# A change to a kernel

A Trainium2 kernel in raw Bass. Each change is traced through the code before it is run; then its result is given, and at the end why.

## The inputs

From the reference program:

~~~python
D_MODEL = 1024
BATCH = 1
SEQ = 256
DEPTH = 2
N_MIXERS = 2
ROPE_THETA = 500000.0
ROT_DIM = 16
Q_BLOCK = 128
NORM_EPS = 1e-6
NEG_INF = -1e30
DA_HEAD_DIM = 64
DA_V_DIM = 2 * DA_HEAD_DIM
DA_HEADS = D_MODEL // DA_V_DIM
NSA_HEAD_DIM = 64
NSA_HEADS = D_MODEL // NSA_HEAD_DIM
NSA_KV_GROUPS = 2
NSA_HEADS_PER_GROUP = NSA_HEADS // NSA_KV_GROUPS
NSA_CMP_BLOCK = 32
NSA_CMP_STRIDE = 16
NSA_CMP_HIDDEN = 4 * NSA_HEAD_DIM
NSA_SEL_BLOCK = 64
NSA_TOP_N = 16
NSA_WINDOW = 512
NSA_FORCE = 1e4
NSA_IN_DIM = NSA_HEADS * NSA_HEAD_DIM + 6 * NSA_KV_GROUPS * NSA_HEAD_DIM + 3 * NSA_HEADS
MOE_GROUPS = 4
MOE_EXPERTS_PER_GROUP = 8
MOE_EXPERTS = MOE_GROUPS * MOE_EXPERTS_PER_GROUP
MOE_TOP_K = 2
MOE_HIDDEN = D_MODEL // 4
GRID_W = 64
ROPE_THETA_2 = 10000.0
EPS = 1e-6
PLE_DIM = 256
MLA_HEADS = 8
MLA_Q_LORA = 256
MLA_KV_LORA = 128
MLA_NOPE = 64
MLA_ROPE = 32
MLA_V = 64
GLA_HEADS = 4
GLA_DK = 64
GLA_DV = 128
GLA_GATE_RANK = 16
GLA_GATE_NORM = 16.0
GLA_CHUNK = 64
def setup_inputs(seed=0):
    out = dict(first_inputs(seed))
    for name, value in second_inputs(seed + 1).items():
        if name != "x":
            out[name + "_2"] = value
    return out
def setup_inputs(seed=0):
    import zlib
    import numpy as np
    out = dict(_drawn_inputs(seed))
    spreads = {}
    factors = {'diff_lambda': 6.576,
     'diff_subln_g': 3.99,
     'nsa_cmp_pos': 8.0,
     'nsa_cmp_b1': 8.0,
     'moe_b_group': 8.0,
     'moe_b_expert': 6.658,
     'mla_q_norm_2': 8.0,
     'mla_kv_norm_2': 8.0,
     'gla_gate_w_fwd_2': 4.258,
     'gla_gate_b_fwd_2': 8.0,
     'gla_gate_w_bwd_2': 4.289,
     'gla_gate_b_bwd_2': 8.0,
     'gla_norm_2': 8.0,
     'gqa_q_norm_2': 8.0,
     'gqa_k_norm_2': 8.0,
     'ple_gate_b_2': 8.0}
    for name, (base, spread) in spreads.items():
        noise = np.random.default_rng([zlib.crc32(name.encode()), seed]).standard_normal(out[name].shape)
        drawn = base * np.exp(spread * noise) if base else spread * noise
        out[name] = __import__('jax').numpy.asarray(drawn.astype(out[name].dtype))
    for name, factor in factors.items():
        out[name] = (out[name] * factor).astype(out[name].dtype)
    return out
~~~

## The kernel

This version passes the check below. Parts that the changes do not touch are left out, as marked.

~~~python
import itertools
import math
from contextlib import ExitStack
import numpy as np
import concourse.bass as bass
from concourse import mybir
F32 = mybir.dt.float32
BF16 = mybir.dt.bfloat16
I32 = mybir.dt.int32
U32 = mybir.dt.uint32
ALU = mybir.AluOpType
ACT = mybir.ActivationFunctionType
AX = mybir.AxisListType.X
P = 128
T = 256
TT = T // P
D = 1024
C = D // P
# ... lines 19 to 37 left out
E2_GROUPS = E2 // 4
# ... lines 39 to 55 left out
ADA_FIRST = 2
ADA_STEP = {"diff": (0, 1, 2, 3, 5), "nsa": (1, 5, 9)}
ADA_X = {"diff": 0, "nsa": 6}
ADA_ROUTER = {0: 5, 1: 9}
# ... lines 60 to 121 left out
def program(nc, A, out):
    ctx = ExitStack()
    with ctx:
        sems = {}
        def S(name):
            if name not in sems:
                sems[name] = ctx.enter_context(nc.semaphore(name))
            return sems[name]
        def sb(name, shape, dt=F32):
            return ctx.enter_context(nc.sbuf_tensor(name, shape, dt))
        ps = ctx.enter_context(nc.psum_tensor("ps", [P, 8, 512], F32))
# ... lines 133 to 162 left out
        rt = sb("rt", [P, 1100])
# ... lines 164 to 167 left out
        Dg, DAg = Dp[:, :, 0:P], Dp[:, :, P:2 * P]
# ... lines 169 to 181 left out
        ident = K("ident")
# ... lines 183 to 208 left out
        sq = kT[:, :, :].rearrange("p c t -> p (c t)")
        rowsA = qT[:, 0:2, :].rearrange("p c t -> p (c t)")[:, 0:3 * P].rearrange("p (a n) -> p a n", a=3)
        posi = yT[:, 2, :].bitcast(I32)
# ... lines 212 to 219 stand in the diff
        vtok = vt[:, :].rearrange("p (a n) -> p a n", a=TT)
        tail_rows = [tiles(qT, 0, 4), tiles(qT, 4, 4)]
        ada_rows01 = ptb[:, 0, :]
# ... lines 223 to 238 left out
        n_slot = [4 * ADA_FIRST]
        ada_slots = [4 * p for p in range(ADA_FIRST)]
# ... lines 241 to 400 left out
        for tt in range(TT):
# ... lines 402 to 460 left out
        span = {a: range(ph[a], ph[b]) for a, b in zip(phases, phases[1:])}
# ... lines 462 to 477 left out
        def tok_bank(tt):
            return 2 + 4 * tt
# ... lines 480 to 503 left out
        def await_need(eng, need):
            name, value = evacuated(need[1]) if need[0] == "job" else need
            eng.wait_ge(S(name), value)
# ... lines 507 to 594 left out
        for k, xs in st_span.items():
            for i, x in enumerate(xs):
# ... lines 597 to 602 left out
                if x["last"] and (at := i) in ADA_STEP.get(k, ()):
                    a = ADA_X[k] + ADA_STEP[k].index(at)
                    o_user["ada", a] = len(users)
# ... lines 606 to 617 left out
        gE = [[vt[:, 0:512], vt[:, 512:1024], vt[:, 1024:1536]], [rt[:, 0:512], rt[:, 512:1024], scr[:, 0:512]]]
# ... lines 619 to 627 left out
        def rtv(first, n, parts=P, **kw):
            v = rt[0:parts, first:first + n]
            return v.rearrange("p (a n) -> p a n", **kw) if kw else v
        rt_lg = rtv(0, 72, a=TT)
        rt_g8, rt_m8, rt_oh4 = rtv(72, 16, a=TT), rtv(88, 16, a=TT), rtv(104, 8, a=TT)
# ... lines 633 to 639 stand in the diff
        rt_new, rt_count = rtv(700, E1_PLACES, 1), rtv(750, E1_PLACES, 1)
        def rt_sel(n):
            return rtv(368, TT * n, a=TT)
# ... lines 643 to 654 left out
        def _(sp):
            for tt in range(TT):
                sp.dma_start(sq[:, 1024 * tt:1024 * tt + 1024], A["x"][0, P * tt:P * tt + P, :]).then_inc(S("x_in"), 16)
            def load(n, dst, src, wait=True):
                if n >= RING:
                    sp.wait_ge(S("slot_used"), n - RING + 1)
                sp.dma_start(dst, src).then_inc(S(f"slot{n % RING}"), 16)
# ... lines 662 to 668 left out
            def late(dst, src):
                sp.dma_start(dst, src).then_inc(S("late_params"), 16)
# ... lines 671 to 695 left out
            def load_experts1(m):
# ... lines 697 to 699 left out
                def fixed(s):
                    n, (w, j) = n0 + s, divmod(s, 4)
                    sp.wait_ge(S("slot_used"), n - RING + 1)
                    sp.dma_start(ring[:, n % RING, :], srcs[w][m, E1_FIXED[j]]).then_inc(S(f"slot{n % RING}"), 16)
                def block_at(g, j):
                    q = E1_LATER * j + g - 1
                    return (sp.value_load(ids[0:1, 0, q:q + 1], min_val=0, max_val=E1 - 1),
                            sp.value_load(ids[0:1, 1, q:q + 1], min_val=0, max_val=1))
                def routed(g, s, e, on):
                    n, w = n0 + 12 * g + s, s // 4
                    sp.wait_ge(S("slot_used"), n - RING + 1)
                    sp.dma_start(ring[:, n % RING, :], srcs[w][m, e], cond=on > 0).then_inc(S(f"slot{n % RING}"), 16)
                for s in range(12):
                    fixed(s)
                sp.wait_ge(S("ids_ready"), m + 1)
# ... lines 715 to 718 left out
            def load_experts2(l):
# ... lines 720 to 731 left out
                def load_guests(gs):
                    for g in gs:
                        at = 0
                        for piece in guests[g]:
                            n = piece.shape[-1]
                            sp.dma_start(piece, rows(0, GUESTS[g])[:, at:at + n]).then_inc(S(f"guest{g}"), 16)
# ... lines 738 to 740 left out
                sp.wait_ge(S("att_go"), 3 + l)
                load_guests(range(0, 3))
# ... lines 743 to 749 stand in the diff
                expert_slots(0, range(12 + len(GUESTS), 24))
                load_jobs(span[f"gate{l}"][1:2])
                expert_slots(0, range(24, 32))
                load_jobs(span[f"gate{l}"][2:4])
                expert_slots(0, range(32, 48))
                for i in range(1, E2_GROUPS):
                    expert_slots(i, range(48))
            load_ada(range(ADA_FIRST))
            load_jobs(span["diff"][:2])
            sp.dma_start(cst[:, N_FIRST:N_CST], A["consts"][:, N_FIRST:N_CST]).then_inc(S("consts_rest"), 16)
            load_jobs(span["diff"][2:4])
            for l in range(2):
                sp.dma_start(yT[:, 4 * l:4 * l + 2, :], A["p_2"][l, 0].rearrange("(a p) n -> p a n", p=P))\
                    .then_inc(S("p_in"), 16)
            load_jobs(span["diff"][4:])
            load_late()
            load_ada(range(ADA_FIRST, ADA_FIRST + 5))
            load_jobs("diff_out")
            load_ada([ADA_FIRST + ADA_ROUTER[0]])
            load_experts1(0)
            load_jobs("nsa")
            load_ada(range(ADA_FIRST + 6, ADA_FIRST + 9))
            load_jobs("nsa_out")
            load_ada([ADA_FIRST + ADA_ROUTER[1]])
# ... lines 774 to 782 left out
            for n, (tt, h) in enumerate(itertools.product(range(TT), range(2))):
                sp.wait_ge(S("out_ready"), n + 1)
                sp.dma_start(out[0, P * tt:P * tt + P, 512 * h:512 * h + 512], h_tok[:, tt, 512 * h:512 * h + 512])\
                    .then_inc(S("stored"), 16)
            sp.wait_ge(S("stored"), 16 * 2 * TT)
        @block.tensor
        def _(pe):
# ... lines 790 to 792 left out
            def tr(dst, src, k=P):
                return nc.tensor.transpose(dst, src, ident[0:k, 0:k])
            def project(js):
                for j in js:
                    jb = jobs[j]
                    chunked = jb["need"] and jb["need"][0] == "h_ready"
                    if isinstance(jb["need"], tuple) and not chunked:
                        pe.wait_ge(S(jb["need"][0]), jb["need"][1])
                    if jb["new"]:
                        slot_in(jb["slot"])
                    if jb["bank"] == GATE_BANK:
                        if jobs[j - 1]["bank"] == GATE_BANK:
                            await_need(pe, ("job", j - 1))
                    elif j >= 2:
                        await_need(pe, ("job", j - 2))
                    if chunked and jb["bank"] == GATE_BANK:
                        pe.wait_ge(S("xn_ready"), 4 * scaled(jb["need"][1]))
                    for x, grp in enumerate(jb["mm"](slot_view(jb["slot"], jb["k"], jb["cols"]), jb["bank"])):
                        for i, (o, l, r, *flags) in enumerate(grp):
                            if chunked and x == 0:
                                name, value = h_chunk(jb["need"][1] - 1, i)
                                pe.wait_ge(S(name), value)
                            start, stop = flags or (i == 0, i == len(grp) - 1)
                            last = mmul(o, l, r, start=start, stop=stop)
                    last.then_inc(S(finished(j)[0]), 1)
                    after(j)
# ... lines 819 to 851 left out
            def pn_spread(i):
# ... lines 853 to 856 left out
                for c in range(n // T):
                    for tt in range(TT):
                        for h in range(w):
                            at, m = pn_columns(i, c, tt).start + h, P // w
                            last = mmul(ps[m * h:m * h + m, 5 + i % 2, T * c + P * tt:T * c + P * tt + P],
                                        pn[:, at:at + 1].to_broadcast([P, m]), ident, start=True, stop=True)
# ... lines 863 to 879 left out
            def idle_products(bank, count):
                for _ in range(count):
                    mmul(ps[:, bank, 0:T], K("ones"), cst[:, 0:T], start=True, stop=True)
            def norm(n):
# ... lines 884 to 889 left out
                if n:
                    idle_products(7, 8)
            def turn_pair(n, a):
                pe.wait_ge(S(x_pair(n, a)[0]), x_pair(n, a)[1])
# ... lines 894 to 901 stand in the diff
                        last = mmul(ps[:, 4, 64 * tt:64 * tt + N_LOGITS[m]], xT[:, k, P * tt:P * tt + P],
                                    wr[m][:, k, :], start=(k == 0 and tt == 0), stop=(k == C - 1),
# ... lines 904 to 906 left out
            def router_rows(m, bank, c0):
                for k in range(C):
                    last = mmul(ps[:, bank, c0:c0 + N_LOGITS[m]], gain_of(2 * m + 1, k)[1].to_broadcast([P, P]),
# ... lines 910 to 917 left out
                else:
                    for k in range(C):
                        last = mmul(ps[:, bank, c0 + 16:c0 + 32], gain_of(2 * m + 1, k)[0].to_broadcast([P, P]),
                                    wr[m][:, k, :], start=(k == 0), stop=(k == C - 1))
                last.then_inc(S("row_mm"), 1)
            def norm_router(n, out, fill=()):
                m = n // 2
                for a in range(4):
                    project([span[out][a]])
# ... lines 927 to 931 left out
                        turn_pair(n, a - 1)
                        logits(m, a - 1)
# ... lines 934 to 941 stand in the diff
                    for j in range(4):
                        last = mmul(dst[32 * j:32 * j + 32, :], cpad[:, k, :], ada_view(n)[:, k % 2, T * j:T * j + T],
                                    start=(k == 0), stop=(k == C - 1))
                    if k % 2:
                        last.then_inc(S("slot_used"), 1)
# ... lines 947 to 950 left out
            def ada_other(x):
                ada_part(ADA_FIRST + x, ps[:, o_bank(o_user["ada", x]), 0:T])
            def ada_columns(xs, banks):
                pe.wait_ge(S("ada_evac"), 1 + xs[-1] + 1)
                for i, x in enumerate(xs):
                    for h in range(2):
                        last = tr(ps[:, banks[i // 2], T * (i % 2) + P * h:T * (i % 2) + P * h + P],
                                  ada_rows[x][:, P * h:P * h + P])
                last.then_inc(S("modT_mm"), 1)
            def attention(name):
                xs = st_span[name]
                ada = ADA_STEP.get(name, ())
                def scores(x):
# ... lines 964 to 966 left out
                    if x["causal"]:
                        for u, (q, k, _) in enumerate(x["pairs"]):
                            mmul(ps[:, b + u, 0:P], q[:, 0:P], k[:, 0:P], start=True, stop=False, skip_group_check=True)
                        for u, (q, k, _) in enumerate(x["pairs"]):
# ... lines 971 to 975 left out
                    else:
                        for tt in range(TT):
                            for u, (q, k, _) in enumerate(x["pairs"]):
# ... lines 979 to 996 left out
                def values(x):
# ... lines 998 to 1017 left out
                    else:
                        for i in range(2):
                            for u, r in enumerate(x["rows"]):
# ... lines 1021 to 1025 left out
                if name == "nsa":
                    pe.wait_ge(S("vt_ready"), 2)
                    for tt in range(TT):
                        for g in range(2):
                            last = tr(ps[:, 7, T * tt + P * g:T * tt + P * g + P], sc_rows[:, g, P * tt:P * tt + P])
                    last.then_inc(S("sc_mm"), 1)
                scores(xs[1])
                for i, x in enumerate(xs):
# ... lines 1034 to 1036 left out
                    if name == "nsa" and i == 1:
                        pe.wait_ge(S("pc_ready"), 1)
                        b = o_bank(o_user["pc"])
                        for g in range(2):
                            for tt in range(TT):
                                last = tr(ps[:, b, T * g + P * tt:T * g + P * tt + P],
                                          PC[:, tt, 8 * g:8 * g + 8, :].rearrange("p h n -> p (h n)"))
                        last.then_inc(S("pct_mm"), 1)
                    if i >= 1:
                        values(xs[i - 1])
                        if i - 1 in ada:
                            ada_other(ADA_X[name] + ada.index(i - 1))
                values(xs[-1])
            def rank_of(sel, n, m):
                pe.wait_ge(S("sel_ready"), m + 1)
                mmul(ps[:, 5, 0:n], K("before"), sel[:, 0, :], start=True, stop=True)
# ... lines 1053 to 1087 stand in the diff
                last.then_inc(S("sel_mm"), 1)
                rank_of(rt_sel(E2), E2, m).then_inc(S("rank_mm"), 1)
                idle_products(4, 1)
# ... lines 1091 to 1097 left out
            def experts1(m):
# ... lines 1099 to 1143 left out
                def hidden_T(g):
                    pe.wait_ge(S("e1_hid"), g0 + g + 1)
                    for c in range(2):
                        last = tr(ps[:, 6, P * c:P * c + P], hid[:, c:ff:2])
# ... lines 1148 to 1163 left out
                for g in range(E1_GROUPS):
                    gate_up(g)
                    if g == 0:
                        pe.wait_ge(S("Lw_ready"), m + 1)
                        for a in range(4):
                            for tt in range(TT):
                                o0 = T * (a % 2) + P * tt
                                last = mmul(ps[:, 2 + a // 2, o0:o0 + P], Lw[:, a, tt:tt + 1].to_broadcast([P, P]), ident,
# ... lines 1172 to 1181 left out
            def experts2(m):
                l = m - 2
                def slot_of(i, s):
                    if i == 0 and s in GUESTS:
                        g = GUESTS.index(s)
                        pe.wait_ge(S(f"guest{g}"), 16 * len(guests[g]) * (l + 1))
# ... lines 1188 to 1193 stand in the diff
                            pe.wait_ge(S("xg_ready"), 2 * (E2_GROUPS * l + i) + kk // 2 + 1)
                        for a in range(2):
                            s = 8 * kk + 4 * a
                            w = [slot_of(i, s + j) for j in range(4)]
                            for k2, h, j in itertools.product(range(2), range(2), range(4)):
                                k = 2 * kk + k2
                                last = mmul(ps[32 * j:32 * j + 32, 2 * a + h, :], xg[:, k, 32 * j:32 * j + 32],
# ... lines 1201 to 1206 stand in the diff
                    for which, name in enumerate(("ln2_g_2", "ln2_b_2")):
                        if which:
                            pe.wait_ge(S("tail_rows"), 1)
                        for c in range(C):
                            last = mmul(ps[:, 4 + c // 4, P * (c % 4):P * (c % 4) + P],
                                        col(name, C + c).to_broadcast([P, P]), ident, start=True, stop=True)
                        last.then_inc(S("tail_mm"), 1)
                def last_residual():
                    for tt in range(TT):
                        for c in range(C):
                            mmul(ps[:, 2 * tt + c // 4, P * (c % 4):P * (c % 4) + P], xT[:, c, P * tt:P * tt + P], ident,
# ... lines 1218 to 1224 left out
                def down(i):
                    for kk in range(4):
                        if final(l, i) and kk >= 2:
                            if kk == 2:
                                pe.wait_ge(S("tail_rows"), 2)
                            idle_products(4, 10)
# ... lines 1231 to 1237 left out
                pe.wait_ge(S("tok_ready"), m + 1)
                pe.wait_ge(S("D_ready"), E2_GROUPS * l + 1)
                gather()
# ... lines 1241 to 1257 stand in the diff
                    for c in range(C):
                        last = tr(ps[:, 4 + c // 4, P * (c % 4):P * (c % 4) + P], hid2[:, c:E2_FF:C])
                    last.then_inc(S("hT_mm"), 1)
                    if i == 0:
                        project(span[f"gate{l}"][3:])
                    pe.wait_ge(S("hidT_ready"), n)
                    if i + 1 < E2_GROUPS:
                        pe.wait_ge(S("D_ready"), n + 1)
                        gather()
                    if i == 0:
                        await_need(pe, ("job", span[f"gate{l}"][-1]))
# ... lines 1269 to 1276 left out
                    for c in range(C):
                        if c % 4 == 0:
                            pe.wait_ge(S(f"Y_ready{c // 4}"), n)
                        b = c // 2 if i < E2_GROUPS - 1 else last_bank(c // 2)
                        last = mmul(ps[:, b, T * (c % 2):T * (c % 2) + T], Yg2[:, P * c:P * c + P], Cg[:, :],
                                    start=True, stop=True)
                        if i == E2_GROUPS - 1 and c % 2:
                            last.then_inc(S("y_pair"), 1)
                    if i < E2_GROUPS - 1:
# ... lines 1286 to 1459 left out
        def _(act):
            func = nc.scalar.activation
            chain = [0]
            def link(ins):
                chain[0] += 1
                ins.then_inc(S("act_chain"), 1)
                act.wait_ge(S("act_chain"), chain[0])
            def ada_row(x, bank):
                act.wait_ge(S("slot_used"), ada_slot(ADA_FIRST + x, 3) + 1)
                func(ada_rows[x], ps[:, bank, 0:T], ACT.Copy).then_inc(S("ada_evac"), 1)
            def evacuate(js):
                for j in js:
                    if jobs[j]["eng"] == "act":
                        act.wait_ge(S(finished(j)[0]), finished(j)[1])
                        jobs[j]["evac"](jobs[j]["bank"]).then_inc(S("proj_evac"), 1)
            def squares(n):
                for a in range(4):
                    name, value = ("xc_ready", 2 * (n - 6) + a + 1) if n >= 5 else x_pair(n, a)
                    act.wait_ge(S(name), value)
# ... lines 1479 to 1482 left out
            def gain(n):
                if n == 0:
                    act.wait_ge(S("gain_ready"), 1)
                dst = hT if n < 4 else xT
# ... lines 1487 to 1520 left out
            def attention(name):
                xs = st_span[name]
                ada = ADA_STEP.get(name, ())
                def exps(x):
# ... lines 1525 to 1528 left out
                    for tt, cols in enumerate([slice(0, P), slice(P, P + T)] if x["causal"] else
# ... lines 1530 to 1547 left out
                def after(i):
                    if i in ada:
                        x = ADA_X[name] + ada.index(i)
                        ada_row(x, o_user["ada", x] % 2)
                for i, x in enumerate(xs):
# ... lines 1553 to 1566 left out
                move(xs[-1])
                after(len(xs) - 3)
                after(len(xs) - 2)
# ... lines 1570 to 1576 stand in the diff
                    last = func(*rows, ACT.Copy, scale=rstd[:, tt:tt + 1])
                else:
                    last = func(*rows, ACT.Identity, scale=rstd[:, tt:tt + 1], bias=away[:, tt:tt + 1])
                if tt == 1:
                    last.then_inc(S("tok_ready"), 1)
            def root(m):
                func(misc[:, 54:55], eps_col, ACT.Sqrt)
                act.wait_ge(S("max_ready"), 2 * m + 1)
                func(rstd, mean_var[:, :, 1], ACT.Sqrt, bias=eps_col).then_inc(S("sum_ready"), 1)
                func(misc[:, 57:58], eps_col, ACT.Exp)
            def route1(m):
# ... lines 1588 to 1594 left out
                act.wait_ge(S("v10_ready"), m + 1)
                func(rt_c[:, 6:8], rt_c[:, 4:6], ACT.Exp).then_inc(S("e1_ready"), 1)
                tokens(m, 1)
# ... lines 1598 to 1613 stand in the diff
                    act.wait_ge(S("e1_xg_mm"), x0 + half + 1)
                    for c in range(4):
                        by, add = gathered_gain(m, 4 * half + c)
# ... lines 1617 to 1642 left out
            def experts2(m):
# ... lines 1644 to 1652 left out
                gathered(E2_GROUPS * l + 1)
                for i in range(E2_GROUPS):
                    n = E2_GROUPS * l + i + 1
                    act.wait_ge(S("C_mm"), n)
# ... lines 1657 to 1690 left out
            def param(dst, src):
                act.dma_start(dst, src).then_inc(S("params"), 16)
# ... lines 1693 to 1710 left out
            act.dma_start(posi, A["positions"].to_broadcast([P, T])).then_inc(S("others"), 16)
# ... lines 1712 to 1726 left out
            act.wait_ge(S("slot_used"), 4 * ADA_FIRST)
# ... lines 1728 to 1780 left out
            evacuate(span["odd"][0:1])
            for s in range(6):
                pn_square(8 + s)
                evacuate(span["odd"][s + 1:s + 2])
                pn_roots(2 + s)
            evacuate(span["odd"][7:])
# ... lines 1787 to 1791 left out
            func(rstd, mean_var[:, :, 1], ACT.Sqrt, bias=eps_col).then_inc(S("std_ready"), 1)
        @block.vector
        def _(dve):
            V = nc.vector
            chain = [0]
            def link(ins):
                chain[0] += 1
                ins.then_inc(S("dve_chain"), 1)
                dve.wait_ge(S("dve_chain"), chain[0])
            def pairs(dst, by, op):
                for a in range(4):
                    b = by.rearrange("p (o t) -> p o t", o=1).to_broadcast([P, 2, T])
                    yield V.tensor_tensor(dst[:, 2 * a:2 * a + 2, :], xT[:, 2 * a:2 * a + 2, :], b, op)
# ... lines 1805 to 1816 left out
            def normalise_x(n):
                dve.wait_ge(S("rstd_mm"), n // 2 - 1)
                for ins in pairs(xT, ps[:, 7, 0:T], ALU.mult):
                    last = ins
                link(last)
                for ins in pairs(xT, ps[:, 7, T:2 * T], ALU.add):
# ... lines 1823 to 1835 stand in the diff
                squares = mean_var[:, :, 1]
                if m < 2:
                    link(V.tensor_tensor(away, mean_var[:, :, 0], mean_var[:, :, 0], ALU.mult))
                    V.tensor_tensor(squares, away, squares, ALU.add).then_inc(S("max_ready"), 1)
                else:
                    V.tensor_scalar(away, mean_var[:, :, 0], -1.0, None, ALU.mult).then_inc(S("max_ready"), 1)
                dve.wait_ge(S("sum_ready"), 2 * m + 1)
                ins = V.reciprocal(rstd, rstd)
                if m >= 2:
                    link(ins)
                    ins = V.tensor_tensor(away, away, rstd, ALU.mult)
                ins.then_inc(S("rstd_ready"), 1)
                dve.wait_ge(S("rstd_ready"), m + 1)
            def logits(m):
                n = N_LOGITS[m]
                dve.wait_ge(S("logits"), m + 1)
                for tt in range(TT):
                    last = V.scalar_tensor_tensor(rt_lg[:, tt, 0:n], ps[:, 4, 64 * tt:64 * tt + n], rstd[:, tt:tt + 1],
                                                  router_row[m], ALU.mult, ALU.add)
                link(last)
            def router_weights(m, bank=4, c0=128):
# ... lines 1857 to 1861 left out
                link(V.tensor_tensor(wr[m][:, :, :], wr[m][:, :, :],
                                     by.rearrange("p (k o) -> p k o", o=1).to_broadcast([P, C, N_LOGITS[m]]), ALU.mult))
                if m >= 2:
                    mean = rt_t8b[:, 0:E2]
                    link(V.tensor_scalar(mean, ps[:, bank, c0 + 16:c0 + 32], 1.0 / D, None, ALU.mult))
                    link(V.tensor_tensor(wr[m][:, :, :], wr[m][:, :, :],
                                         mean.rearrange("p (o n) -> p o n", o=1).to_broadcast([P, C, E2]), ALU.subtract))
            def gain(n):
                dst = hT if n < 4 else xT
                dve.wait_ge(S("xn_ready"), 4 * scaled(n) + 4)
                for c in range(GAIN_ACT, C):
                    by, add = gain_of(n, c)
                    if add is None:
                        last = V.tensor_scalar(dst[:, c, :], dst[:, c, :], by, None, ALU.mult)
                    else:
                        last = V.tensor_scalar(dst[:, c, :], dst[:, c, :], by, add, ALU.mult, ALU.add)
# ... lines 1878 to 1920 left out
            def attention(name, compress=None, weigh=None):
# ... lines 1922 to 1932 left out
                def normalise(x):
# ... lines 1934 to 1936 left out
                    if x["kind"] == "diff":
                        link(V.tensor_tensor(r[:, 1:4:2], r[:, 1:4:2], coef[:, 0:2], ALU.mult))
                        for tt, cols in enumerate((slice(0, P), slice(P, P + T))):
                            last = V.tensor_scalar(p[:, 0, cols], p[:, 0, cols], r[:, 2 * tt:2 * tt + 1], None, ALU.mult)
                        link(last)
                        for tt, cols in enumerate((slice(0, P), slice(P, P + T))):
                            last = V.scalar_tensor_tensor(p[:, 1, cols], p[:, 1, cols], r[:, 2 * tt + 1:2 * tt + 2],
                                                          p[:, 0, cols], ALU.mult, ALU.add)
                    else:
# ... lines 1946 to 1948 left out
                        for tt, cols in enumerate((slice(0, P), slice(P, P + T)) if x["causal"] else
                                                  (slice(0, T), slice(T, 2 * T))):
                            w = cols.stop - cols.start
                            rb = r[:, 2 * tt:2 * tt + 2].rearrange("p (u o) -> p u o", o=1).to_broadcast([P, 2, w])
# ... lines 1953 to 1962 left out
                for i, x in enumerate(xs):
# ... lines 1964 to 1973 left out
            def residual(name, m=None, gate=None):
                for j in span[name]:
# ... lines 1976 to 1982 stand in the diff
                        for a in range(2):
                            c = 2 * s + a
# ... lines 1985 to 1991 left out
            def route1(m):
# ... lines 1993 to 2005 left out
                link(V.tensor_tensor(rt_oh4, iota[:, 0:4].rearrange("p (o n) -> p o n", o=1).to_broadcast([P, TT, 4]),
                                     rt_c[:, 8:10].rearrange("p (a o) -> p a o", o=1).to_broadcast([P, TT, 4]),
                                     ALU.is_equal))
                msk = rt_oh4.rearrange("p a (g o) -> p a g o", o=1).to_broadcast([P, TT, 4, 8])
# ... lines 2010 to 2021 left out
                link(V.tensor_tensor(rt_oh.rearrange("p b a n -> p (b a) n"),
                                     iota[:, 0:E1].rearrange("p (o n) -> p o n", o=1).to_broadcast([P, 4, E1]),
                                     rt_c[:, 10:14].rearrange("p (a o) -> p a o", o=1).to_broadcast([P, 4, E1]),
# ... lines 2025 to 2144 left out
            def dispatch2(l, e):
# ... lines 2146 to 2153 left out
                dve.wait_ge(S("D_ready"), E2_GROUPS * l + e // 4 + 1)
                for tt in range(TT):
                    last = V.tensor_tensor(blocks(DAg[:, tt, :]), blocks(Dg[:, tt, :]), column(0, tt), ALU.mult)
                last.then_inc(S("DA_ready"), 1)
            def embedding(l):
                for a in range(4):
                    dve.wait_ge(S(evacuated(span[f"gate{l}"][a])[0]), evacuated(span[f"gate{l}"][a])[1])
# ... lines 2161 to 2166 left out
            def experts2(m):
# ... lines 2168 to 2170 left out
                for i in range(E2_GROUPS):
                    n = E2_GROUPS * l + i + 1
                    if i + 1 < E2_GROUPS:
                        dve.wait_ge(S("DA_ready"), n)
                        dve.wait_ge(S("xg_mm"), 2 * n)
                        dve.wait_ge(S("C_mm"), n)
# ... lines 2177 to 2185 left out
                    if i < E2_GROUPS - 1:
# ... lines 2187 to 2194 left out
            def last_norm():
                for h in range(2):
                    for tt in range(TT):
                        dve.wait_ge(S("y_pair"), 4 + 2 * h + tt + 1)
# ... lines 2199 to 2205 stand in the diff
                for tt in range(TT):
                    for h in range(2):
                        cols = slice(512 * h, 512 * h + 512)
                        last = V.scalar_tensor_tensor(h_tok[:, tt, cols], ps[:, 2 * tt + h, :], mean_var[:, tt, 0:1],
                                                      tail_rows[0][:, cols], ALU.subtract, ALU.mult)
                    if tt == 0:
                        dve.wait_ge(S("std_ready"), plain(8) + 1)
                        last = V.reciprocal(rstd, rstd)
                    link(last)
                    for h in range(2):
                        cols = slice(512 * h, 512 * h + 512)
                        V.scalar_tensor_tensor(h_tok[:, tt, cols], h_tok[:, tt, cols], rstd[:, tt:tt + 1],
                                               tail_rows[1][:, cols], ALU.mult, ALU.add).then_inc(S("out_ready"), 1)
            def gla_stage():
# ... lines 2220 to 2223 left out
                for d in range(2):
# ... lines 2225 to 2228 left out
                    lb = gdec[d][:, 0, :].rearrange("p (n o) -> p n o", o=1).to_broadcast([P, 8, 64])
# ... lines 2230 to 2239 left out
                for d in range(2):
                    dve.wait_ge(S("at_mm"), d + 1)
                    V.tensor_copy(kdt[d].rearrange("p a n -> p (a n)"), ps[:, 2 + d, :])
                    tri = K("tri_f" if d == 0 else "tri_b").rearrange("p (o n) -> p o n", o=1).to_broadcast([P, 8, P])
# ... lines 2244 to 2267 left out
            def ada_vectors(l, i0, n, src, count):
                dve.wait_ge(S("modT_mm"), count)
                for h in range(2):
                    v = src.rearrange("p (i h x) -> p i h x", h=2, x=P)[:, :, h, 0:P:32]
                    dst = mod[:, l, 8 * i0:8 * i0 + 8 * n].rearrange("p (i j h) -> p i j h", i=n, h=2)[:, :, :, h]
# ... lines 2273 to 2292 left out
            V.tensor_scalar(trib[:, :], K("before"), -NEG, None, ALU.mult)
# ... lines 2294 to 2378 left out
            def weigh_compressed():
# ... lines 2380 to 2389 left out
                V.tensor_tensor(PCf, PCf, rt[:, 480:512].rearrange("p (h o) -> p h o", o=1)
                                .to_broadcast([P, 32, NCMP]), ALU.mult).then_inc(S("pc_ready"), 1)
# ... lines 2392 to 2445 left out
~~~

## The check

Each version is built for the chip and then run in the instruction-level simulator with its race detector on. The run must end, and the outputs must be finite and agree with the reference within bounds. A version can fail by a data race, a semaphore race, a deadlock, NaN or inf, wrong values, a read of memory that it has not written, or a refusal by the build. The simulator fills memory that was never written with NaN and refuses most reads of bytes that still belong to an earlier tile. The race detector takes semaphore waits and drains, with what follows from them, as order. Queue order serves between TensorE's matmuls and transposes, except in the row-tile case below; on another engine it does not order a compute instruction's write after an earlier compute instruction's read, whatever the distance. It also counts as data races, when nothing orders them, two engines on one PSUM bank and 32-partition quadrant, reads included; two matmuls from different row tiles of one tiling mode into one bank and quadrant; and two Pool instructions in which different Q7 cores both read or both write the same 16 partitions, the cores being counted from each operand's start partition. A wait on an engine's compute instruction covers its earlier compute instructions. Most reads of SBUF or PSUM bytes last written under another tensor's name are refused, padding included.

## Change 1, to the kernel above

~~~diff
--- before.py
+++ after.py
@@ -212,8 +212,8 @@
         wr = [wrb[:, C * 36 * m:C * 36 * m + C * 36].rearrange("p (k n) -> p k n", k=C) for m in range(2)]
         wr += [wrb[:, C * (72 + 16 * m):C * (88 + 16 * m)].rearrange("p (k n) -> p k n", k=C) for m in range(2)]
         rstd, away = misc[:, 50:52], misc[:, 52:54]
-        moments = rt[:, 1044:1068].rearrange("p (a h s) -> p a h s", a=TT, h=2)
-        mean_var = rt[:, 1068:1072].rearrange("p (a s) -> p a s", a=TT)
+        moments = rt[:, 1044:1092].rearrange("p (a h s) -> p a h s", a=TT, h=4)
+        mean_var = rt[:, 956:960].rearrange("p (a s) -> p a s", a=TT)
         by_chunk = rt[:, 0:128].rearrange("p (a k j) -> p a k j", a=2, k=C)
         router_row = [colsA[:, 2, 32:68], colsA[:, 2, 68:104], colsA[:, 2, 104:120], colsA[:, 1, 108:124]]
         N_LOGITS = (36, 36, 16, 16)
@@ -633,7 +633,7 @@
         rt_le, rt_L = rtv(112, 64, a=TT), rtv(304, 64, a=TT)
         rt_oh = rt[:, 176:304].rearrange("p (b a n) -> p b a n", b=2, a=TT)
         rt_c, rt_e, rt_t8 = rtv(432, 20), rtv(452, 8), rtv(460, 8, 32)
-        rt_t8b = rtv(1072, 16)
+        rt_t8b = rtv(684, 16)
         rt_nblk, rt_nblkB, rt_base, rt_cmp = rtv(468, 1, 32), rtv(470, P, 32), rtv(600, 35), rtv(640, E1_PLACES, 32)
         rt_rank, rt_over, rt_at = rtv(820, 64, a=TT), rtv(884, 32), rtv(980, 64, a=TT)
         rt_selT, rt_m8e = rtv(700, T, E2), rtv(960, 8, E2)
@@ -743,7 +743,7 @@
                 sp.wait_ge(S("v_done"), st_span[("mla", "gqa")[l]][-1]["n"] + 1)
                 load_guests(range(3, 5))
                 expert_slots(0, range(7, 11))
-                sp.wait_ge(S("tok_mm"), 2 * (2 + l) + 1)
+                sp.wait_ge(S("tok_mm"), 4 * (2 + l) + 2)
                 load_guests(range(5, 7))
                 expert_slots(0, range(11, 12))
                 load_jobs(span[f"gate{l}"][0:1])
@@ -894,8 +894,7 @@
                 for tt in range(TT):
                     for c in (2 * a, 2 * a + 1):
                         last = tr(ps[:, tok_bank(tt) + c // 4, P * (c % 4):P * (c % 4) + P], xT[:, c, P * tt:P * tt + P])
-                if a % 2:
-                    last.then_inc(S("tok_mm"), 1)
+                last.then_inc(S("tok_mm"), 1)
             def logits(m, a):
                 for k in (2 * a, 2 * a + 1):
                     for tt in range(TT):
@@ -934,8 +933,8 @@
                 turn_pair(n, 3)
                 logits(m, 3)
                 project(fill[0:2])
-            def ada_part(p, dst, chunks=range(C)):
-                for k in chunks:
+            def ada_part(p, dst):
+                for k in range(C):
                     n = ada_slot(p, k // 2)
                     if k % 2 == 0:
                         slot_in(n)
@@ -1053,35 +1052,31 @@
                 mmul(ps[:, 5, 64:64 + n], K("ones"), sel[:, 0, :], start=True, stop=False)
                 return mmul(ps[:, 5, 64:64 + n], K("before"), sel[:, 1, :], start=False, stop=True)
             def route1(m):
-                ada = ADA_FIRST + ADA_ROUTER[m], ps[:, 0, 0:T]
-                ada_part(*ada, range(0, 4))
+                ada_part(ADA_FIRST + ADA_ROUTER[m], ps[:, 0, 0:T])
+                idle_products(1, 4)
                 sel = rt_sel(E1)
                 pe.wait_ge(S("sel_ready"), m + 1)
                 mmul(ps[0:32, 4, 320:321], sel[:, 0, :], K("ones")[:, 0:1], start=True, stop=False)
                 mmul(ps[0:32, 4, 320:321], sel[:, 1, :], K("ones")[:, 0:1], start=False, stop=True)\
                     .then_inc(S("blocks_mm"), 1)
                 rank_of(sel, E1, m).then_inc(S("rank_mm"), 1)
-                ada_part(*ada, range(4, 6))
                 pe.wait_ge(S("blocks_ready"), 2 * m + 1)
                 mmul(ps[:, 4, 64:96], rt_nblkB, K("before")[0:32, 0:32], start=True, stop=True)
                 mmul(ps[:, 4, 96:97], rt_nblkB, K("ones")[0:32, 0:1], start=True, stop=True)
                 mmul(ps[0:32, 4, 98:99], K("before")[0:32, 0:32], rt_nblk, start=True, stop=True)\
                     .then_inc(S("blocks_mm"), 1)
-                ada_part(*ada, range(6, 8))
                 pe.wait_ge(S("blocks_ready"), 2 * m + 2)
                 mmul(ps[0:1, 4, 256:256 + E1_PLACES], K("ones")[0:32, 0:1], rt_cmp, start=True, stop=True)\
                     .then_inc(S("blocks_mm"), 1)
                 ada_columns([ADA_ROUTER[m]], (5,))
-                idle_products(1, 4)
+                idle_products(1, 2)
             def route2(m):
-                values = list(span[f"value{m - 2}"])
-                project(values[2:3])
                 pe.wait_ge(S("aff_ready"), m - 1)
                 for tt in range(TT):
                     last = tr(ps[0:E2, 5, 256 + P * tt:256 + P * tt + P], affL[:, 0, tt, 0:E2])
                 last.then_inc(S("affT_mm"), 1)
-                project(values[3:])
-                idle_products(4, 4)
+                project(span[f"value{m - 2}"][2:])
+                idle_products(4, 1)
                 pe.wait_ge(S("selT_ready"), m - 1)
                 for tt in range(TT):
                     last = tr(ps[:, 5, 128 + 16 * tt:144 + 16 * tt], rt_selT[:, P * tt:P * tt + P], k=E2)
@@ -1188,6 +1183,17 @@
                         return [v for x in guests[g] for v in halves(x)]
                     slot_in(e2_slot[l, i, s])
                     return halves(ring[:, e2_slot[l, i, s] % RING, :])
+                def turn_weights(i):
+                    pe.wait_ge(S("DA_ready"), E2_GROUPS * l + i + 1)
+                    for tt in range(TT):
+                        last = tr(ps[:, 6, P * tt:P * tt + P], DAg[:, tt, :])
+                    last.then_inc(S("C_mm"), 1)
+                def spread_deviations():
+                    for tt in range(TT):
+                        for a, x in enumerate((rstd, away)):
+                            last = mmul(ps[:, 7, T * a + P * tt:T * a + P * tt + P],
+                                        x[:, tt:tt + 1].to_broadcast([P, P]), ident, start=True, stop=True)
+                    last.then_inc(S("rstd_mm"), 1)
                 def gate_up(i):
                     for kk in range(4):
                         if kk % 2 == 0:
@@ -1201,6 +1207,9 @@
                                             w[j][2 * k2 + h], start=(k == 0), stop=(k == C - 1))
                                 if k2 and h and not (i == 0 and s + j in GUESTS):
                                     last.then_inc(S("slot_used"), 1)
+                            if i == 0 and s == 0:
+                                turn_weights(0)
+                                spread_deviations()
                         if i == 0 and kk:
                             project(span[f"gate{l}"][kk - 1:kk])
                 def last_rows():
@@ -1241,17 +1250,8 @@
                 await_need(pe, ("job", span[f"value{l}"][-1]))
                 for i in range(E2_GROUPS):
                     n = E2_GROUPS * l + i + 1
-                    pe.wait_ge(S("DA_ready"), n)
-                    for tt in range(TT):
-                        last = tr(ps[:, 6, P * tt:P * tt + P], DAg[:, tt, :])
-                    last.then_inc(S("C_mm"), 1)
-                    if i == 0:
-                        for tt in range(TT):
-                            for a, x in enumerate((rstd, away)):
-                                last = mmul(ps[:, 7, T * a + P * tt:T * a + P * tt + P],
-                                            x[:, tt:tt + 1].to_broadcast([P, P]), ident, start=True, stop=True)
-                        last.then_inc(S("rstd_mm"), 1)
                     if i:
+                        turn_weights(i)
                         pe.wait_ge(S("y_added"), n - l - 1)
                     gate_up(i)
                     pe.wait_ge(S("hid_ready"), n)
@@ -1570,7 +1570,7 @@
                 after(len(xs) - 1)
             def tokens(m, tt):
                 if tt == 0:
-                    act.wait_ge(S("tok_mm"), 2 * m + 2)
+                    act.wait_ge(S("tok_mm"), 4 * m + 4)
                     act.wait_ge(S("rstd_ready"), m + 1)
                 rows = h_tokk[:, tt].rearrange("p k q -> p q k"), psf(tok_bank(tt), 2).rearrange("p (q k) -> p q k", k=C)
                 if m < 2:
@@ -1598,16 +1598,15 @@
                 ada_row(ADA_ROUTER[m], 0)
             def route2(m):
                 root(m)
-                evacuate(span[f"value{m - 2}"][0:1])
                 act.wait_ge(S("max_ready"), 2 * m + 2)
                 for tt in range(TT):
                     last = func(affL[:, 0, tt, 0:E2], rt_lg[:, tt, 0:E2], ACT.Exp, bias=rt_c[:, tt:tt + 1],
                                 accum_out=rt_c[:, 2 + tt:3 + tt])
                 last.then_inc(S("sum_ready"), 1)
-                evacuate(span[f"value{m - 2}"][1:3])
+                evacuate(span[f"value{m - 2}"][0:2])
                 tokens(m, 0)
                 tokens(m, 1)
-                evacuate(span[f"value{m - 2}"][3:])
+                evacuate(span[f"value{m - 2}"][2:])
             def experts1(m):
                 n0, ff, x0 = slot_moe[m], E1_FF, E1_HALVES * m
                 def gathered_first(half, bank):
@@ -1823,13 +1822,14 @@
                     ins.then_inc(S("xn_ready"), 1)
                 gain(n)
                 await_norm(dve, n)
-            def half_moments(m, h):
-                dve.wait_ge(S("tok_mm"), 2 * m + h + 1)
+            def pair_moments(m, a):
+                dve.wait_ge(S("tok_mm"), 4 * m + a + 1)
                 for tt in range(TT):
-                    last = V.bn_stats(moments[:, tt, h, :], ps[:, tok_bank(tt) + h, :])
+                    last = V.bn_stats(moments[:, tt, a, :], ps[:, tok_bank(tt) + a // 2, T * (a % 2):T * (a % 2) + T])
                 return last
             def deviation(m):
-                link(half_moments(m, 1))
+                pair_moments(m, 2)
+                link(pair_moments(m, 3))
                 for tt in range(TT):
                     last = V.bn_aggr(mean_var[:, tt, :], moments[:, tt, :, :].rearrange("p h s -> p (h s)"))
                 link(last)
@@ -1976,7 +1976,8 @@
                     if gate is not None and j == span[name][0]:
                         router_weights(gate)
                     if m is not None and j == span[name][3]:
-                        half_moments(m, 0)
+                        pair_moments(m, 0)
+                        pair_moments(m, 1)
                     s, r = jobs[j]["evac"], res_no[j]
                     dve.wait_ge(S(finished(j)[0]), finished(j)[1])
                     if gate is not None:
@@ -2199,7 +2200,7 @@
                         last = V.bn_stats(moments[:, tt, h, :], ps[:, 2 * tt + h, :])
                 link(last)
                 for tt in range(TT):
-                    last = V.bn_aggr(mean_var[:, tt, :], moments[:, tt, :, :].rearrange("p h s -> p (h s)"))
+                    last = V.bn_aggr(mean_var[:, tt, :], moments[:, tt, 0:2, :].rearrange("p h s -> p (h s)"))
                 last.then_inc(S("var_ready"), 1)
                 dve.wait_ge(S("var_ready"), 1)
                 dve.wait_ge(S("tail_rows"), 2)
~~~

### Trace

1. Hunks in order.
 - `moments` grows from `rt[:, 1044:1068]` to `rt[:, 1044:1092]` (h=4). `mean_var` moves to `rt[:, 956:960]`.
 - `rt_t8b` moves from 1072 to 684, 16 wide.
 - SP's wait on `tok_mm` becomes `4 * (2 + l) + 2`.
 - `turn_pair` increments `tok_mm` for every pair, four per router.
 - `ada_part` loses its `chunks` argument.
 - `route1` on TensorE runs the ada part whole, on bank 0, with idle products on bank 1. `route2` runs `value` jobs 2 onward after the `affT_mm` transposes.
 - `turn_weights` (bank 6, `DA_ready`, `C_mm`) and `spread_deviations` (bank 7, `rstd_mm`) move inside `gate_up(0)`.
 - ScalarE `tokens` waits for `4 * m + 4`, and `route2` evacuates `value` jobs in a new grouping.
 - VectorE `half_moments` becomes `pair_moments`: 256 columns of bank `tok_bank(tt) + a // 2`.
 - `residual` calls pairs 0 and 1, and `last_norm` aggregates `0:2`.

2. Placement in `rt`. The tile is `[P, 1100]`. `moments` needs 2·4·6 = 48 columns, so 1044 to 1092 fits, and `rt_at` ends at 1044. `mean_var` at 956:960 lies between `rt_selT` (700 + 256 = 956) and `rt_m8e` (from 960). `rt_over` ends at 916 and `rt_at` starts at 980. `rt_t8b` takes 684:700; `rt_base` ends at 635, `rt_selT` starts at 700, and `rt_cmp` starts at 640 with `E1_PLACES` columns. The constant is left out, but `rt_new` at 700 and `rt_count` at 750 hold `E1_PLACES` columns each, so it is at most 50. A value above 44 would overlap; `rt_base` is 35 wide. Does `gE`, which uses `rt[:, 512:1024]`, destroy a live `mean_var`? `deviation` rewrites it for each router and `last_norm` again, and later steps use `rstd` and `away` in `misc`. No printed line reads a stale value.

3. The statistics. `last_norm` writes `moments[:, tt, h, :]` for h = 0, 1 and aggregates `moments[:, tt, 0:2, :]`: only freshly written groups. In `deviation` four groups of 256 columns are aggregated, all written by pairs 0 to 3. The values are right provided that the reads are ordered.

4. The counts of `tok_mm`. For router m the increments are 4m+1 to 4m+4. Formerly value 2m+1 came after pair 1 and 2m+2 after pair 3. SP's `4 * (2 + l) + 2` is after pair 1 of router 2+l, as before. `tokens` waits for 4m+4, after pair 3, as before. All increments come from TensorE's one queue in program order, so no printed wait is met by a different increment.

5. Which banks does each pair use? `turn_pair` writes `ps[:, tok_bank(tt) + c // 4, P * (c % 4):...]`, and `tok_bank` is 2 for tt=0 and 6 for tt=1.
 - a=0: c = 0, 1, banks 2 and 6, columns 0:256.
 - a=1: c = 2, 3, the same banks 2 and 6, columns 256:512.
 - a=2: c = 4, 5, banks 3 and 7, columns 0:256.
 - a=3: c = 6, 7, the same banks 3 and 7, columns 256:512.
 `pair_moments(m, a)` reads on VectorE bank `tok_bank(tt) + a // 2` over all 128 partitions after `dve.wait_ge(S("tok_mm"), 4 * m + a + 1)`, that is, after pair a only. The Trainium skill's PSUM page states that two engines on one bank and quadrant collide even at disjoint columns, with no arbitration.

6. Is pair 1's write ordered against the read of pair 0? In `residual` both calls stand at `j == span[name][3]`, before job 3's wait. By then VectorE has issued the adds of jobs 0 to 2, so `x_pair(n, 1)` has been signalled. `norm_router` projects job a and then turns pair a-1, so `turn_pair(n, 1)` follows project 2. VectorE's earlier wait is on `finished` of job 2, which precedes that turn. `pair_moments(m, 0)` waits for 4m+1, which covers pair 0 only. VectorE's read of bank 2 and TensorE's write of bank 2 at columns 256:512 therefore have no printed edge. In time the turn may well have ended, since job 2's adds run in between, but the wait does not require it. Lines 927 to 931 are left out, so this pair is set down as very likely rather than closed.

7. Pair 2 against pair 3. `deviation` begins with `pair_moments(m, 2)`, waiting for 4m+3, and reads banks 3 and 7. `turn_pair(n, 3)` starts with `pe.wait_ge(S(x_pair(n, a)[0]), x_pair(n, a)[1])`: it needs the last residual pair, which VectorE's `residual` produces just before routing. That signal releases TensorE to write banks 3 and 7 at columns 256:512, while VectorE goes on to read those banks after pair 2. Value 4m+3 is met already after project 3 and `turn_pair(n, 2)`, so the wait does not hold VectorE for pair 3. The wait for 4m+4 stands only in the next call, `pair_moments(m, 3)`, after the reads. In the other direction, TensorE waits for `x_pair`, an increment from before the reads. So neither order is enforced, and the two run nearly together. The start of VectorE `route1` (lines 1993 to 2005) is left out; an earlier wait there could close it, but the explicit 4m+3 wait would then have no purpose. The removed `half_moments(m, 1)` waited for 2m+2, after both pairs of the bank, so it never met a write in that bank.

8. `ada_part` in `route1`. Eight chunks with `start=(k == 0)` and `stop=(k == C - 1)` on bank 0, as before, and the slots are freed in the same order. `idle_products(1, 4)` writes bank 1 after `turn_pair(n, 3)`, hence after the last residual add has read its projection bank. No cycle appears: the ada slots load without anything from routing.

9. `route2`. `project(fill[0:2])` gives `value` jobs 0 and 1; `project(...[2:])` needs them evacuated. ScalarE evacuates them after its `max_ready` wait and the Exp. The VectorE steps behind that need `logits` and `sum_ready`, which TensorE and ScalarE give beforehand. `aff_ready` needs nothing from jobs 2 onward, so no deadlock closes.

10. `gate_up(0)`. `turn_weights(0)` runs once, at `kk == 0`, `a == 0`, after the `slot_used` increment. `turn_weights` uses bank 6 and `spread_deviations` bank 7, while the gate and up products of `gate_up` write banks 0 to 3. The old code wrote banks 6 and 7 after the gather and before `gate_up`; the new place is later, with a stronger `xg_ready` wait ahead. For i ≥ 1 `turn_weights(i)` still precedes `gate_up`, so `C_mm` counts n in order. The `DA_ready` wait depends on `D_ready` and VectorE's dispatch, not on `gate_up`. This closes.

11. Weighing. Arithmetic, space and counts close. The fault is one of granularity: the semaphore now counts half banks, while the collision rule is per bank and quadrant. Steps 6 and 7 give unordered TensorE writes and VectorE reads in banks 2/6 and 3/7 at each router. The pair 2 against pair 3 case is strongest, because the signal that releases the write precedes the read. The forecast is a data race by PSUM bank conflict, first met at router 0.

Verdict before the run: it fails with a data race (chance of passing: 7 in 100).

### Result

The version failed with a data race.

~~~text
PsumBankConflict: PSUM bank conflict (core 0): DVE READ(ps) and the earlier PE WRITE(ps) both use PSUM bank 2, partitions 0-31, and nothing orders them: the earlier instruction is PE instruction #685 and engine DVE is only synchronized with PE instructions through #683.
Prior Instruction I-5265 :  PE Matmult out=[dt.float32@ps_set+1408:[[4096, 128], [1, 128]]] in=[dt.float32@cst_set:[[3001, 128], [1, 128]], dt.float32@xT_set+768:[[2048, 128], [1, 128]]] start_tensor_calc=True stop_tensor_calc=True is_transpose=True tile_size=(128, 128) tile_position=(0, 0) 
Current Instruction I-14453 : DVE BNStats wait:S[tok_mm]>=1 out=[dt.float32@rt_set+1044:[[1100, 128], [1, 6]]] in=[dt.float32@ps_set+1024:[[4096, 128], [1, 256]]] 
~~~

## Trying a fix

Step 6 found it. PE #685 is pair 1's c=3 transpose (`ps` 1408: bank 2, column 384); DVE's `tok_mm>=1` for pair 0 covers PE only through #683, while BNStats reads from 1024. Every read must wait for its bank's second pair, which mends step 7 too.

~~~diff
--- before.py
+++ after.py
@@ -1824,5 +1824,5 @@
                 await_norm(dve, n)
             def pair_moments(m, a):
-                dve.wait_ge(S("tok_mm"), 4 * m + a + 1)
+                dve.wait_ge(S("tok_mm"), 4 * m + 2 * (a // 2) + 2)
                 for tt in range(TT):
                     last = V.bn_stats(moments[:, tt, a, :], ps[:, tok_bank(tt) + a // 2, T * (a % 2):T * (a % 2) + T])
~~~

Pairs 0 and 1 now wait for 4m+2, pairs 2 and 3 for 4m+4, so no transpose of a bank is left when its statistics are read. These are the points at which the old `half_moments` waited, so no cycle is added. The counts of SP and ScalarE stay. What remains is a second fault hidden so far: the moved columns of `rt` beside left-out users, or the later `turn_weights`. Both look sound in the printed lines. Chance of passing: 83 in 100.

The patched version passed the check.

The try reads #683 wrongly as the reach of `tok_mm>=1`. #685 is the second transpose of pair 1, while `logits(m, 0)` and the products of job 2 come after pair 0, so `tok_mm>=1` alone reaches less far. #683 fits VectorE's earlier wait on `finished` of job 2. The conflict is the same.

The run confirms that the patched waits order the bank reads and that the rest of the change builds and agrees with the reference; it was not run on a chip. The patch cures the fault. It gives up the overlap of one pair's statistics with the other pair's transposes in that bank. The 256-column groups stay, and no printed wait uses counts 4m+1 and 4m+3 any more. No run tested another hunk alone.

## Why change 1 failed

The rule that decides is the one in step 5, from the Trainium skill's PSUM page: the unit is bank and 32-partition quadrant, so disjoint columns do not help. Before the change `tok_mm` rose only after a bank's second pair, and that protected the whole-bank read. On a chip an actual overlap raises `PSUM_COLLISION` and mostly returns wrong data to the reader; whether it overlaps there is not run.

The trace in hindsight. Steps 5 and 6 held and decided the case. Step 11's "strongest" is a ranking, not what was met first: the run stopped at pair 0 against pair 1, so pair 2 against pair 3 was never reported, and the patched version orders both. Steps 6 and 7 rested partly on left-out lines (927 to 931 and the start of VectorE `route1`). Step 2 left the room between `rt_cmp` and `rt_t8b` open; the patched version keeps `rt_t8b` at 684 and passes. The changes of steps 8 to 10 to `route1`, `route2` and `gate_up` stay in it too, so the check accepts them together.

To carry over. When a semaphore is split into finer steps so that a consumer may read PSUM earlier, check every TensorE write still due in the same bank and 32-partition quadrant, not merely in the columns read. Either the consumer's wait must cover that write, or TensorE must wait for the read before it writes.
